# A change to a kernel

A Trainium2 kernel in raw Bass. Each change is traced through the code before it is run; then its result is given, and at the end why.

## The inputs

From the reference program:

~~~python
D_MODEL = 2048
BATCH = 1
SEQ = 256
DEPTH = 1
DEC_BATCH = 8
DEC_SEQ = 8
PAST_LEN = 2048
PAGE_SIZE = 128
D_MIX = 2 * D_MODEL
D_SSM = D_MIX // 2
D_CONV = D_MIX - D_SSM
SSD_HEAD_DIM = 64
SSD_HEADS = D_SSM // SSD_HEAD_DIM
SSD_GROUPS = 4
SSD_REP = SSD_HEADS // SSD_GROUPS
SSD_STATE = 128
SSD_CONV_W = 4
SSD_CHUNK = 128
D_XBC = D_SSM + 2 * SSD_GROUPS * SSD_STATE
CONF_CONV_W = 31
D_FF = 4 * D_MODEL
Z_END = D_SSM
XBC_END = Z_END + D_XBC
DT_END = XBC_END + SSD_HEADS
N_IN = DT_END + 2 * D_CONV
EPS = 1e-6
kernel_name = "hymba_ssd_conformer_sandwich_decoder_step"
_drawn_inputs = setup_inputs
def setup_inputs(seed: int = 0) -> dict:
    key = jax.random.key(seed)
    ks = jax.random.split(key, 24)
    nrm = lambda k, s, sc: jax.random.normal(k, s, jnp.float32) * sc
    dt0 = jnp.exp(jax.random.uniform(ks[8], (DEPTH, SSD_HEADS), jnp.float32) * (math.log(0.1) - math.log(0.001)) + math.log(0.001))
    dt_bias = dt0 + jnp.log(-jnp.expm1(-dt0))
    a_log = jnp.log(jax.random.uniform(ks[9], (DEPTH, SSD_HEADS), jnp.float32, 1.0, 16.0))
    return {
        "x_prompt": nrm(ks[0], (BATCH, SEQ, D_MODEL), 1.0),
        "x_sample": nrm(ks[1], (DEC_BATCH, DEC_SEQ, D_MODEL), 1.0),
        "state_ssm": nrm(ks[2], (DEPTH, DEC_BATCH, SSD_HEADS, SSD_HEAD_DIM, SSD_STATE), 0.3),
        "state_ssd_conv": nrm(ks[3], (DEPTH, DEC_BATCH, SSD_CONV_W - 1, D_XBC), 1.0),
        "state_conformer_conv": nrm(ks[4], (DEPTH, DEC_BATCH, CONF_CONV_W - 1, D_CONV), 0.5),
        "w_in": nrm(ks[5], (DEPTH, D_MODEL, N_IN), D_MODEL ** -0.5),
        "ssd_conv_w": nrm(ks[6], (DEPTH, SSD_CONV_W, D_XBC), SSD_CONV_W ** -0.5),
        "ssd_conv_b": nrm(ks[7], (DEPTH, D_XBC), 0.02),
        "dt_bias": dt_bias,
        "a_log": a_log,
        "d_skip": 1.0 + nrm(ks[10], (DEPTH, SSD_HEADS), 0.1),
        "ssd_norm_w": 1.0 + nrm(ks[11], (DEPTH, D_SSM), 0.05),
        "conf_conv_w": nrm(ks[12], (DEPTH, CONF_CONV_W, D_CONV), CONF_CONV_W ** -0.5),
        "conf_conv_b": nrm(ks[13], (DEPTH, D_CONV), 0.02),
        "conf_norm_w": 1.0 + nrm(ks[14], (DEPTH, D_CONV), 0.05),
        "conf_norm_b": nrm(ks[15], (DEPTH, D_CONV), 0.02),
        "w_out": nrm(ks[16], (DEPTH, D_MIX, D_MODEL), D_MIX ** -0.5),
        "norm_pre_mix": 1.0 + nrm(ks[17], (DEPTH, D_MODEL), 0.05),
        "norm_post_mix": 1.0 + nrm(ks[18], (DEPTH, D_MODEL), 0.05),
        "norm_pre_mlp": 1.0 + nrm(ks[19], (DEPTH, D_MODEL), 0.05),
        "norm_post_mlp": 1.0 + nrm(ks[20], (DEPTH, D_MODEL), 0.05),
        "w_up": nrm(ks[21], (DEPTH, D_MODEL, D_FF), D_MODEL ** -0.5),
        "w_down": nrm(ks[22], (DEPTH, D_FF, D_MODEL), D_FF ** -0.5),
    }
def setup_inputs(seed=0):
    import zlib
    import numpy as np
    out = dict(_drawn_inputs(seed))
    spreads = {}
    factors = {'conf_conv_b': 3.335, 'conf_norm_b': 6.93}
    for name, (base, spread) in spreads.items():
        noise = np.random.default_rng([zlib.crc32(name.encode()), seed]).standard_normal(out[name].shape)
        drawn = base * np.exp(spread * noise) if base else spread * noise
        out[name] = __import__('jax').numpy.asarray(drawn.astype(out[name].dtype))
    for name, factor in factors.items():
        out[name] = (out[name] * factor).astype(out[name].dtype)
    return out
~~~

## The kernel

This version passes the check below. Parts that the changes do not touch are left out, as marked.

~~~python
from contextlib import ExitStack
import numpy as np
import concourse.bass as bass
from concourse import mybir
F32 = mybir.dt.float32
F32R = mybir.dt.float32r
BF16 = mybir.dt.bfloat16
ALU = mybir.AluOpType
ACT = mybir.ActivationFunctionType
ds = bass.ds
P = 128
D = 2048
NT = D // P
SEQ = 256
NB, DS = 8, 8
TOK = SEQ + NB * DS
HEADS, HD, GROUPS, STATE = 32, 64, 4, 128
D_XBC = D + 2 * GROUPS * STATE
NX = D_XBC // P
TAPS, XTAPS = 31, 4
HALO, XHALO = TAPS - 1, XTAPS - 1
D_FF = 4 * D
COL_Z, COL_XBC, COL_DT, COL_GLU = 0, D, D + D_XBC, D + D_XBC + HEADS
# ... lines 24 to 33 left out
R_CONV, R_CB, R_NW, R_NB, R_SSD, R_PREMIX, R_POSTMIX, R_PREMLP, R_POSTMLP, R_XW, R_XB, R_DSKIP = (
    1, 32, 33, 34, 35, 36, 37, 38, 39, 40, 44, 0)
NROW = 45
Q_DT, Q_GLU, Q_XBC, Q_Z, Q_WC, Q_WS, Q_MLP = 0, 1, 17, 29, 37, 45, 53
# ... lines 38 to 42 left out
class Steps:
    def __init__(self, sem):
        self.sem, self.at, self.made = sem, 0, 0
    def inc(self, ins):
        ins.then_inc(self.sem, 1)
        self.at = self.at + 1
        self.made += 1
        return self.at
    def enter(self, i, first, per):
        self.top, self.per, self.first = self.at, per, first
        self.at = (i - first) * per + self.top
        self.made = 0
    def leave(self, turns):
        assert self.made == self.per, (self.made, self.per)
        self.at = self.top + turns * self.per
def build(nc, x_prompt, x_sample, state_ssm, state_ssd_conv, state_conf, w_in, ssd_conv_w, ssd_conv_b,
# ... lines 59 to 61 left out
    with ExitStack() as ctx:
        def sem(name):
            return ctx.enter_context(nc.semaphore(name))
# ... lines 65 to 67 left out
        def place(name, shape, dt=F32, at=None):
            size = int(np.prod(shape[1:])) * (2 if dt == BF16 else 4)
            size = -(-size // 32) * 8
            off = cursor[0] if at is None else at
            if at is None:
                cursor[0] += size
            assert off + size <= 53200, (name, off, size)
            return nc.alloc_sbuf_tensor_at(name, shape, dt, offset=base + 4 * off)
        a_off = 0
        ahi = place("ahi", [P, NT, TOK], F32R)
        alo = place("alo", [P, NT, TOK], F32R)
        raw = place("raw", [P, 4, 4, 256])
        whi = place("whi", [P, 4, 4, 256], F32R)
        wlo = place("wlo", [P, 4, 4, 256], F32R)
        ar = cursor[0]
# ... lines 83 to 86 left out
        xn = place("xn", [P, 3, D], at=ar)
        xt0 = place("xt0", [P, NT, TOK], at=ar + 6144)
        cst = place("cst", [4 * HALO, 2, D], at=ar + 11264)
        sst = place("sst", [NB * XHALO, D_XBC], at=ar + 15360)
        prow = place("prow", [NROW, D], at=ar + 18432)
        prow2 = place("prow2", [XTAPS + 1, D_XBC - D], at=ar + 20480)
# ... lines 93 to 109 left out
        par = place("par", [P, NT, NROW])
        sw = place("sw", [P, NX, XTAPS + 1])
        ident = place("ident", [P, P])
        identb = place("identb", [P, P], BF16)
        ones = place("ones", [P, P])
# ... lines 115 to 124 left out
        rb = place("rb", [P, TOK])
# ... lines 126 to 136 left out
        msum = place("msum", [P, TOK])
        own = cursor[0]
        sqb = place("sqb", [P, 4, TOK])
# ... lines 140 to 145 stand in the diff
        hb = place("hb", [HEADS, 3, TOK], BF16, at=ar + 18432 + 9 * TOK)
        wgt = place("wgt", [P, 2, TOK], at=sm)
        h0 = place("h0", [P, 2, NB, P], at=sm + 640)
# ... lines 149 to 159 left out
        ps = ctx.enter_context(nc.psum_tensor("ps", [P, 8, 512], F32))
        raw_ready = [sem(f"raw_ready{s}") for s in range(4)]
        hi_done, weights_used = sem("hi_done"), sem("weights_used")
        lo_done = [sem(f"lo_done{s}") for s in range(4)]
        ahi_done, act_ready = sem("ahi_done"), sem("act_ready")
        read_act, read_dve = sem("read_act"), sem("read_dve")
        pool_turn, act_turn = sem("pool_turn"), sem("act_turn")
# ... lines 167 to 172 stand in the diff
        par_trans, par_copied, par_done = sem("par_trans"), sem("par_copied"), sem("par_done")
        rooted = sem("rooted")
        ss_done, diag_done, rb_mm, rb_done = sem("ss_done"), sem("diag_done"), sem("rb_mm"), sem("rb_done")
        cst_trans, cst_done, sst_trans, sst_done = (
            sem("cst_trans"), sem("cst_done"), sem("sst_trans"), sem("sst_done"))
        xt_stored, halo_zero = sem("xt_stored"), sem("halo_zero")
        dt_act, dt_dve, dt_trans, dt_ready = sem("dt_act"), sem("dt_dve"), sem("dt_trans"), sem("dt_ready")
# ... lines 180 to 210 left out
        in_k, ssd_k, conf_k, up_k = rows(w_in2, 0), rows(w_out2, 0), rows(w_out2, D), rows(w_up2, 0)
# ... lines 212 to 216 left out
        def v_sample1(t, lo, hi):
            return vx[:, t, PEXT:VLEN].rearrange("p (b j) -> p b j", b=NB)[:, :, lo:hi]
# ... lines 219 to 228 left out
        def _(sp):
            for c in range(2):
                sp.dma_start(xn[:, c, :], x_prompt[0, c * P:(c + 1) * P, :]).then_inc(x_in[c], 16)
            sp.dma_start(xn[0:NB * DS, 2, :], x_sample.rearrange("b s d -> (b s) d")).then_inc(x_in[2], 16)
            def load(src, pair, kq, width=256):
# ... lines 234 to 246 stand in the diff
            with sp.Fori(0, 4) as i:
                body(in_k, Q_Z, (COL_Z + 512 * i, COL_Z + 512 * i + 256), i)
            with sp.Fori(0, 4) as i:
                body(conf_k, Q_WC, (512 * i, 512 * i + 256), i)
            with sp.Fori(0, 4) as i:
                body(ssd_k, Q_WS, (512 * i, 512 * i + 256), i)
            with sp.Fori(0, 4) as q:
# ... lines 254 to 261 left out
        def _(pool):
# ... lines 263 to 289 left out
            for m, one in ((sel, 1.0), (nsel, -1.0)):
                for part in range(3):
                    v = st.inc(pool.affine_select(out=m[:], in_=m[:], compare_op=ALU.not_equal, fill=one,
                                                  base=-HEADS * part, pattern=[[-1, HEADS]],
                                                  channel_multiplier=1))
                    pool.wait_ge(pool_step, v)
            v = st.inc(pool.affine_select(out=blk[:], in_=blk[:], compare_op=ALU.is_ge, fill=0.0, base=-64,
                                          pattern=[[-DS, NB]], channel_multiplier=1))
# ... lines 298 to 303 stand in the diff
            pool.dma_start(sst[:], state_ssd_conv[0].rearrange("b j d -> (b j) d")).then_inc(sst_in, 16)
            pool.dma_start(dcol[:, 0:1], dt_bias.rearrange("o h -> h o")).then_inc(dcol_in, 16)
            pool.dma_start(dcol[:, 1:2], a_log.rearrange("o h -> h o")).then_inc(dcol_in, 16)
            pool.dma_start(s_cc[0, :, 0:HALO - DS, :], state_conf[0, :, DS:HALO, :]).then_inc(old_rows, 16)
            pool.memset(xe[:, :, :, 0:XHALO], 0.0)
            pool.memset(msum[:], 0.0)
            pool.wait_ge(x_trans, NT)
            pool.wait_ge(xt_stored, 16)
            pool.memset(vx[:, :, 0:HALO], 0.0).then_inc(halo_zero, 1)
# ... lines 313 to 323 left out
            def store_v(i):
                pool.wait_ge(vtok_ready, i + 1)
                pool.dma_start(p_cc[0, 0, :, ds(256 * i, 256)], vtok[0:HALO, :]).then_inc(vout, 16)
                pool.dma_start(s_cc[0, :, HALO - DS:HALO, ds(256 * i, 256)], vtok[HALO:VNEW, :]
                               ).then_inc(vout, 16)
            def sum_tile(j):
# ... lines 330 to 333 left out
                st.inc(pool.tensor_tensor(seqs(msum[:, SEQ:TOK]), seqs(msum[:, SEQ:TOK]),
                                          v_sample1(j, 0, DS), ALU.add))
            def split(pair0, i, c):
                pair, kq = pair0 + 2 * i + (c + 2) // 4, (c + 2) % 4
                pool.wait_ge(hi_done, 4 * pair + kq + 1)
                pool.tensor_tensor(wlo[:, kq, :, :], raw[:, kq, :, :], whi[:, kq, :, :].bitcast(F32),
# ... lines 340 to 346 stand in the diff
                split(Q_GLU, i, 6)
                split(Q_GLU, i, 7)
                gather_v(i)
# ... lines 350 to 359 stand in the diff
                    pool.wait_ge(xwt_done, i)
                plain()
# ... lines 362 to 420 left out
            pool.wait_ge(act_ready, 2 * NT)
# ... lines 422 to 433 left out
            pool.dma_start(xr[:], xt_dram.rearrange("p (t n) -> p t n", t=NT)).then_inc(xr_in, 16)
# ... lines 435 to 474 left out
        def _(act):
            def root(out, mean_square):
                act.activation(out, mean_square, ACT.Sqrt, bias=eps[:, 0:1]).then_inc(rooted, 1)
            def expect_root():
                act.activation(eps[0:1, 1:2], eps[0:1, 0:1], ACT.Sqrt)
            def split(pair, kq, width=256):
                act.wait_ge(raw_ready[kq], 16 * (pair + 1))
                if not (isinstance(pair, int) and pair == 0):
                    act.wait_ge(weights_used, 4 * pair + kq - 3)
# ... lines 484 to 489 stand in the diff
                         (R_POSTMLP, norm_post_mlp)):
                act.dma_start(prow[r:r + 1, :], w).then_inc(par_in, 16)
            act.dma_start(prow[R_XW:R_XW + XTAPS, :], ssd_conv_w[0, :, 0:D]).then_inc(par_in, 16)
            act.dma_start(prow[R_XB:R_XB + 1, :], ssd_conv_b[:, 0:D]).then_inc(par_in, 16)
            act.dma_start(dsk[:], d_skip).then_inc(dsk_in, 16)
# ... lines 495 to 500 stand in the diff
                act.wait_ge(x_in[c], 16)
                if c:
                    act.wait_ge(ss_done, c)
# ... lines 504 to 542 stand in the diff
                act.activation(xs[:, 12 * h:12 * h + 12, :], ps[:, 5, 0:288].rearrange("p (t r) -> p t r", t=12),
# ... lines 544 to 550 stand in the diff
                if c == 1:
                    act.wait_ge(dt_dve, 1)
                    act.activation(hw[:, 1, :], hw[:, 2, :], ACT.Exp, scale=-1.0)
                    act.activation(dcol[:, 1:2], dcol[:, 1:2], ACT.Exp).then_inc(dt_act, 1)
                if c == 3:
                    act.wait_ge(dt_dve, 2)
                    act.activation(hw[:, 6, :], hw[:, 5, :], ACT.Exp)
                    act.activation(hw[:, 7, :], hw[:, 4, :], ACT.Exp).then_inc(dt_act, 1)
                if c == 7:
                    act.wait_ge(dt_trans, 1)
# ... lines 561 to 567 stand in the diff
            def v_rows(i):
                act.wait_ge(vt_done, i + 1)
                if not (isinstance(i, int) and i == 0):
                    act.wait_ge(vout, 32 * i)
                act.activation(vtok[:], ps[0:VNEW, 5, 0:256], ACT.Copy).then_inc(vtok_ready, 1)
            def conv_begin(j):
                act.wait_ge(conv_turn, j + 1)
                k = TAPS - 1
                w, b = par[:, j, R_CONV + k:R_CONV + k + 1], par[:, j, R_CB:R_CB + 1]
                act.activation(vacc()[:, 0:SEQ], vx[:, j, k:k + SEQ], ACT.Identity, scale=w, bias=b)
# ... lines 578 to 600 stand in the diff
                if not (isinstance(i, int) and i == 0):
                    act.wait_ge(xconv_done, r - 1)
                    act.wait_ge(xw_ready, r - 1)
                buf = xe[:, p, :, XPEXT:XLEN].rearrange("p n (b j) -> p n b j", b=NB)
                act.activation(buf[:, :, :, 0:XHALO],
                               xs[:, ds(4 * i + 2 * p, 2), :].rearrange("p n (b j) -> p n b j", b=NB), ACT.Copy)
                act.activation(xe[:, p, :, XHALO:XPEXT], ps[:, 2 * p:2 * p + 2, 0:SEQ], ACT.Copy)
                act.activation(buf[:, :, :, XHALO:XSEXT],
                               ps[:, 2 * p:2 * p + 2, SEQ:TOK].rearrange("p n (b j) -> p n b j", b=NB),
                               ACT.Copy).then_inc(read_act, 1)
                act.wait_ge(read_act, 8 + 2 * i + p + 1)
                for n in range(2):
                    t = 4 * i + 2 * p + n
                    last = act.activation(xacc(n)[:, 0:XLEN - XHALO], xe[:, p, n, XHALO:XLEN], ACT.Identity,
                                          scale=sw[:, t, XTAPS - 1:XTAPS], bias=sw[:, t, XTAPS:XTAPS + 1])
# ... lines 616 to 624 left out
            def x_rows(i):
# ... lines 626 to 628 left out
                act.activation(xtok[:], ps[0:XNEW, 5, :], ACT.Copy).then_inc(xtok_ready, 1)
            def xbc(i):
                first = isinstance(i, int) and i == 0
# ... lines 632 to 651 left out
            def z_silu(i, p):
                act.wait_ge(weights_used, 4 * (Q_Z + 2 * i + p) + 4)
# ... lines 654 to 678 left out
            for c in range(8):
                ahead(Q_Z, 3, c)
                if c == 0:
                    act.wait_ge(mean_mm, 1)
                    act.activation(rb[:], ps[:, 4, 0:TOK], ACT.Copy).then_inc(mean_done, 1)
# ... lines 684 to 718 left out
            def wc(i, final=False):
                for j in range(4):
                    T = 4 * i + j
                    first = isinstance(i, int) and i == 0 and j == 0
# ... lines 723 to 775 left out
            for t in range(NT):
                act.wait_ge(gn_done, t // 4 + 1)
                act.wait_ge(weights_used, 4 * Q_WS)
                act.activation(ahi[:, t, :], zg[:, t, :], ACT.Copy, scale=par[:, t, R_SSD:R_SSD + 1]
                               ).then_inc(ahi_done, 1)
# ... lines 781 to 786 left out
            for t in range(NT):
                act.wait_ge(x1_done, t + 1)
                act.activation(ahi[:, t, :], mix[:, t, :], ACT.Copy, scale=par[:, t, R_PREMLP:R_PREMLP + 1]
                               ).then_inc(ahi_done, 1)
            act.wait_ge(hout_out, 16 * NT)
            act.wait_ge(pst_out, 16 * NT)
            def up(q, i, start=False):
                for c in range(8):
# ... lines 795 to 798 left out
                    if c % 4 == 3:
# ... lines 800 to 804 left out
                        act.activation(hhi[:, ds(4 * i + 2 * p, 2), :], hs[:], ACT.Copy).then_inc(hhi_done, 1)
            def down(q, i, last=False):
                for c in range(8):
                    if not (last and c >= 6):
                        ahead(q_down(q), i, c)
                    if c % 4 == 3 and isinstance(q, int) and q == 0:
                        p = c // 4
                        act.wait_ge(weights_used, 4 * (q_down(q) + 2 * i + p) + 4)
# ... lines 813 to 832 left out
            for g in range(4):
# ... lines 834 to 839 left out
                col = slice(512 * g, 512 * g + 512)
# ... lines 841 to 844 left out
            act.wait_ge(xt_stored, 16)
# ... lines 846 to 849 left out
        def _(dve):
            st = Steps(dve_step)
            def split(pair, kq, width=256):
                dve.wait_ge(hi_done, 4 * pair + kq + 1)
                dve.tensor_tensor(wlo[:, kq, :, 0:width], raw[:, kq, :, 0:width],
                                  whi[:, kq, :, 0:width].bitcast(F32), ALU.subtract).then_inc(lo_done[kq], 1)
            def ahead(pair0, i, c, shared=False):
                if shared and c:
# ... lines 858 to 894 stand in the diff
            def row(r):
                return hw[:, r, :]
            def dt_part(c):
                if c == 0:
                    dve.wait_ge(dt_act, 1)
                    chain(dve.scalar_tensor_tensor(out=row(A), in0=row(X), scalar=-1.0, in1=row(X),
                                                   op0=ALU.mult, op1=ALU.max))
# ... lines 902 to 907 left out
                if c == 1:
                    dve.wait_ge(dt_act, 2)
# ... lines 910 to 934 left out
                if c == 4:
                    dve.wait_ge(dt_act, 3)
# ... lines 937 to 953 left out
            def make_v(i):
                dve.wait_ge(weights_used, 4 * (Q_GLU + 2 * i + 1) + 4)
                dve.wait_ge(read_act, i + 1)
                dve.tensor_tensor(v_prompt(2 * i, 2, HALO, PEXT), ps[:, 2:4, 0:SEQ], sg[:, :, 0:SEQ], ALU.mult)
                for n in range(2):
                    last = dve.tensor_tensor(v_sample1(2 * i + n, HALO, SEXT), seqs(ps[:, 2 + n, SEQ:TOK]),
                                             seqs(sg[:, n, SEQ:TOK]), ALU.mult)
                last.then_inc(read_dve, 1)
                dve.wait_ge(read_dve, i + 1)
            CUTS = [30, 30, 26, 22, 18, 13, 9, 4, 0]
            part_at = [0] * 2
            def conv(j, c):
                if c == 0:
                    return
                if c == 1:
                    dve.wait_ge(conv_begun, j + 1)
                acc = (vacc()[:, 0:SEQ], seqs(vacc()[:, SEQ:TOK]))
                for k in range(CUTS[c] - 1, CUTS[c + 1] - 1, -1):
                    src = (vx[:, j, k:k + SEQ], v_sample1(j, k, k + DS))
                    for s in range(2):
                        if k < TAPS - 2:
                            dve.wait_ge(dve_step, part_at[s])
                        ins = dve.scalar_tensor_tensor(
                            out=acc[s] if k else src[s], in0=src[s], scalar=par[:, j, R_CONV + k:R_CONV + k + 1],
                            in1=acc[s], op0=ALU.mult, op1=ALU.add)
                        if k == 0 and s == 1:
                            ins.then_inc(conv_turn, 1)
                        else:
                            part_at[s] = st.inc(ins)
            CONV_STEPS = 2 * (TAPS - 1) - 1
# ... lines 984 to 1003 stand in the diff
                for k in range(XTAPS - 2, -1, -1):
                    for n in range(2):
                        t = 4 * i + 2 * p + n
                        acc = xacc(n)[:, 0:XLEN - XHALO]
                        if k < XTAPS - 2:
# ... lines 1009 to 1061 left out
            dve.reciprocal(rb[:], rb[:]).then_inc(var_root, 1)
# ... lines 1063 to 1065 left out
            for gg in range(4):
                if gg == 0:
                    dve.wait_ge(weights_used, 4 * Q_WC)
# ... lines 1069 to 1071 left out
                dve.tensor_copy(ahi[:, t:t + 4, SEQ:TOK].rearrange("p n (b j) -> p n b j", b=NB),
                                v_sample(t, 4, 0, DS)).then_inc(ahi_done, 4)
                dve.wait_ge(ahi_done, NT + 4 * gg + 4)
                dve.tensor_tensor(alo[:, t:t + 4, 0:SEQ], v_prompt(t, 4, 0, SEQ),
                                  ahi[:, t:t + 4, 0:SEQ].bitcast(F32), ALU.subtract)
                dve.tensor_tensor(alo[:, t:t + 4, SEQ:TOK].rearrange("p n (b j) -> p n b j", b=NB),
                                  v_sample(t, 4, 0, DS),
                                  ahi[:, t:t + 4, SEQ:TOK].bitcast(F32).rearrange("p n (b j) -> p n b j", b=NB),
                                  ALU.subtract).then_inc(act_ready, 4)
            xt3 = ps[:, 4, 0:384].rearrange("p (c h d) -> p c h d", c=3, h=2)
            def wc(i):
                for j in range(4):
                    T = 4 * i + j
                    first = isinstance(i, int) and i == 0 and j == 0
# ... lines 1086 to 1114 left out
                    for b in range(NB):
                        col = P + DS * b + DS - 1
# ... lines 1117 to 1169 left out
            for g in range(4):
                if g:
                    dve.wait_ge(x1_done, 4 * g)
                dve.tensor_tensor(t4[:], mix[:, 4 * g:4 * g + 4, :], rb[:].unsqueeze(1).to_broadcast([P, 4, TOK]),
                                  ALU.mult).then_inc(t4_done, 1)
                dve.wait_ge(t4_done, g + 1)
                for n in range(4):
                    t = 4 * g + n
                    dve.scalar_tensor_tensor(out=mix[:, t, :], in0=t4[:, n, :],
                                             scalar=par[:, t, R_POSTMIX:R_POSTMIX + 1], in1=xr[:, t, :],
                                             op0=ALU.mult, op1=ALU.add).then_inc(x1_done, 1)
                for n in range(4):
                    t = 4 * g + n
                    dve.wait_ge(ahi_done, 3 * NT + t + 1)
                    dve.scalar_tensor_tensor(out=alo[:, t, :], in0=mix[:, t, :],
                                             scalar=par[:, t, R_PREMLP:R_PREMLP + 1],
                                             in1=ahi[:, t, :].bitcast(F32), op0=ALU.mult, op1=ALU.subtract
                                             ).then_inc(act_ready, 1)
            dve.wait_ge(pst_out, 16 * NT)
            rbb = rb2[:].unsqueeze(1).to_broadcast([P, 2, TOK])
            def up(q, i, start=False):
                for c in range(8):
# ... lines 1192 to 1197 left out
                    if c % 4 == 3:
                        p = c // 4
                        n = 8 * q + 2 * i + p
                        dve.wait_ge(weights_used, 4 * (q_up(q) + 2 * i + p) + 4)
                        dve.scalar_tensor_tensor(out=rh[:], in0=gemm_bank(p), scalar=0.0, in1=rbb,
                                                 op0=ALU.max, op1=ALU.mult).then_inc(rh_done, 1)
# ... lines 1204 to 1207 left out
            def down(q, i, last=False):
                for c in range(8):
                    if not (last and c >= 6):
                        ahead(q_down(q), i, c)
                    if c % 4 == 3 and not (isinstance(q, int) and q == 0):
                        p = c // 4
                        dve.wait_ge(weights_used, 4 * (q_down(q) + 2 * i + p) + 4)
# ... lines 1215 to 1235 left out
            dve.reciprocal(rb[:], rb[:]).then_inc(rms_done, 1)
            dve.wait_ge(rms_done, 3)
            dve.wait_ge(read_dve, 40)
            for g in range(4):
                dve.wait_ge(x1_done, NT + 4 * g)
                dve.tensor_tensor(t4[:], ya[:, 4 * g:4 * g + 4, :], rb[:].unsqueeze(1).to_broadcast([P, 4, TOK]),
                                  ALU.mult).then_inc(t4_done, 1)
                dve.wait_ge(t4_done, 4 + g + 1)
                for n in range(4):
                    t = 4 * g + n
                    dve.scalar_tensor_tensor(out=mix[:, t, :], in0=t4[:, n, :],
                                             scalar=par[:, t, R_POSTMLP:R_POSTMLP + 1], in1=mix[:, t, :],
                                             op0=ALU.mult, op1=ALU.add).then_inc(x1_done, 1)
        @block.tensor
        def _(pe):
            def granule(pair, kq, bank, hi, lo, tiles=2):
                pe.wait_ge(lo_done[kq], pair + 1)
                for n in range(tiles):
                    out = ps[:, bank + n, 0:TOK]
                    for k in range(4):
                        kk = 4 * kq + k
                        wh, wl = whi[:, kq, k, n * P:(n + 1) * P], wlo[:, kq, k, n * P:(n + 1) * P]
                        pe.matmul(out, wh, hi[:, kk, :], start=(kk == 0), stop=False)
                        pe.matmul(out, wh, lo[:, kk, :], start=False, stop=False)
# ... lines 1260 to 1300 stand in the diff
                pe.wait_ge(sst_in, 16)
                if h:
                    pe.wait_ge(sst_done, h)
                for t in range(12):
# ... lines 1305 to 1314 stand in the diff
                    last = pe.transpose(ps[:, 4, c * 96:(c + 1) * 96], hst[:, off:off + P], ident[0:96, 0:96])
                last.then_inc(dt_trans, 1)
            def turn_v(i):
                pe.wait_ge(vst_ready, i + 1)
                if isinstance(i, int) and i == 0:
                    pe.wait_ge(sst_done, 2)
                else:
                    pe.wait_ge(vtok_ready, i)
                for n in range(2):
# ... lines 1324 to 1351 stand in the diff
                    pe.wait_ge(vtok_ready, 8)
                else:
                    pe.wait_ge(xtok_ready, i)
                for p in range(2):
                    for n in range(2):
                        last = pe.transpose(ps[0:XNEW, 5, (2 * p + n) * P:(2 * p + n + 1) * P], xw[:, p, n, :],
                                            ident[:])
                last.then_inc(xwt_done, 1)
            def xbc(i):
                first = isinstance(i, int) and i == 0
# ... lines 1362 to 1395 left out
            def scan_front(i, j):
                T = 4 * i + j
                first = isinstance(i, int) and i == 0 and j == 0
# ... lines 1399 to 1447 left out
            def scan_back(i, j):
                T = 4 * i + j
                first = isinstance(i, int) and i == 0 and j == 0
# ... lines 1451 to 1478 left out
            def wc(i):
                first = isinstance(i, int) and i == 0
# ... lines 1481 to 1584 left out
~~~

## The check

Each version is built for the chip and then run in the instruction-level simulator with its race detector on. The run must end, and the outputs must be finite and agree with the reference within bounds. A version can fail by a data race, a semaphore race, a deadlock, NaN or inf, wrong values, a read of memory that it has not written, or a refusal by the build. The simulator fills memory that was never written with NaN and refuses most reads of bytes that still belong to an earlier tile.

## Change 1, to the kernel above

~~~diff
--- before.py
+++ after.py
@@ -140,6 +140,8 @@
         t1 = place("t1", [P, 2, TOK], at=own)
         ss = place("ss", [P, 4], at=own + 640)
         diag = place("diag", [P, 3, P], at=own + 648)
+        pmx = place("pmx", [P, NT], at=own + 1032)
+        prow0 = place("prow0", [1, D], at=2 * NT * TOK + 4096 * 2 + 2048)
         dsk = place("dsk", [1, HEADS], at=sm)
         hw = place("hw", [HEADS, 8, TOK], at=ar + 18432)
         hst = place("hst", [96, TOK], at=ar + 18432 + 8 * TOK)
@@ -167,6 +169,7 @@
         dve_step, pool_step = sem("dve_step"), sem("pool_step")
         x_in = [sem(f"x_in{c}") for c in range(3)]
         dsk_in, dsk_done = sem("dsk_in"), sem("dsk_done")
+        pmx_in, pmx_trans, pmx_done = sem("pmx_in"), sem("pmx_trans"), sem("pmx_done")
         par_in, cst_in, sst_in, dcol_in = sem("par_in"), sem("cst_in"), sem("sst_in"), sem("dcol_in")
         consts = sem("consts")
         x_trans, x_copied, t1_done = sem("x_trans"), sem("x_copied"), sem("t1_done")
@@ -234,13 +237,18 @@
                 if not (isinstance(pair, int) and pair == 0):
                     sp.wait_ge(lo_done[kq], pair)
                 sp.dma_start(raw[:, kq, :, 0:width], src).then_inc(raw_ready[kq], 16)
-            for kq in range(4):
-                load(in_k[:, 4 * kq:4 * kq + 4, COL_DT:COL_DT + P], Q_DT, kq, P)
+            for s in range(12):
+                kq, m = s // 3, s % 3
+                col, width = ((COL_DT, P), (COL_GLU + D, 256), (COL_GLU, 256))[m]
+                if s >= 4:
+                    sp.wait_ge(lo_done[s % 4], s // 4)
+                sp.dma_start(raw[:, s % 4, :, 0:width], in_k[:, 4 * kq:4 * kq + 4, col:col + width]
+                             ).then_inc(raw_ready[s % 4], 16)
             def body(mat, pair0, cols, i):
                 for p in range(2):
                     for kq in range(4):
                         load(mat[:, 4 * kq:4 * kq + 4, ds(cols[p] , 256)], pair0 + 2 * i + p, kq)
-            with sp.Fori(0, 8) as i:
+            with sp.Fori(1, 8) as i:
                 body(in_k, Q_GLU, (COL_GLU + D + 256 * i, COL_GLU + 256 * i), i)
             with sp.Fori(0, 6) as i:
                 body(in_k, Q_XBC, (COL_XBC + 512 * i, COL_XBC + 512 * i + 256), i)
@@ -298,6 +306,7 @@
             pool.wait_ge(pool_step, v)
             pool.affine_select(out=blk[:], in_=blk[:], compare_op=ALU.is_ge, fill=0.0, base=64 + DS - 1,
                                pattern=[[DS, NB]], channel_multiplier=-1).then_inc(consts, 1)
+            pool.wait_ge(x_in[2], 16)
             for h in range(2):
                 pool.dma_start(cst[:, h, :], state_conf[0, 4 * h:4 * h + 4].rearrange("b j d -> (b j) d")
                                ).then_inc(cst_in, 16)
@@ -340,7 +349,7 @@
                                    ALU.subtract).then_inc(lo_done[kq], 1)
             def glu(i):
                 first = isinstance(i, int) and i == 0
-                for c in range(1, 6):
+                for c in range(6 if first else 1, 6):
                     split(Q_GLU, i, c)
                 if not first:
                     store_v(i - 1)
@@ -350,10 +359,11 @@
                 if not first:
                     sum_tile(i - 1)
             glu(0)
-            with pool.Fori(1, 8) as i:
-                st.enter(i, 1, 1)
+            glu(1)
+            with pool.Fori(2, 8) as i:
+                st.enter(i, 2, 1)
                 glu(i)
-                st.leave(7)
+                st.leave(6)
             def gather_x(i, p):
                 pool.wait_ge(read_act, 8 + 2 * i + p + 1)
                 if p == 0 and not (isinstance(i, int) and i == 0):
@@ -484,6 +494,7 @@
                 act.activation(whi[:, kq, :, 0:width], raw[:, kq, :, 0:width], ACT.Copy).then_inc(hi_done, 1)
             def ahead(pair0, i, c):
                 split(pair0 + 2 * i + (c + 2) // 4, (c + 2) % 4)
+            act.dma_start(prow0[:], norm_pre_mix).then_inc(pmx_in, 16)
             act.dma_start(prow[R_CONV:R_CONV + TAPS, :], conf_conv_w[0]).then_inc(par_in, 16)
             for r, w in ((R_CB, conf_conv_b), (R_NW, conf_norm_w), (R_NB, conf_norm_b), (R_SSD, ssd_norm_w),
                          (R_PREMIX, norm_pre_mix), (R_POSTMIX, norm_post_mix), (R_PREMLP, norm_pre_mlp),
@@ -495,6 +506,9 @@
             act.dma_start(prow2[0:XTAPS, :], ssd_conv_w[0, :, D:D_XBC]).then_inc(par_in, 16)
             act.dma_start(prow2[XTAPS:XTAPS + 1, :], ssd_conv_b[:, D:D_XBC]).then_inc(par_in, 16)
             act.wait_ge(consts, 3)
+            expect_root()
+            act.wait_ge(pmx_trans, 1)
+            act.activation(pmx[:], ps[:, 4, 480:480 + NT], ACT.Copy).then_inc(pmx_done, 1)
             for c in range(3):
                 n = P if c < 2 else NB * DS
                 junk = xt0[0:n, :, :].rearrange("p a b -> p (a b)")[:, 0:D]
@@ -504,39 +518,34 @@
                 act.activation(junk, xn[0:n, c, :], ACT.Square, accum_out=ss[0:n, c:c + 1]).then_inc(ss_done, 1)
             act.wait_ge(ss_done, 3)
             act.activation(ss[:, 0:3], ss[:, 0:3], ACT.Sqrt, bias=eps[:, 0:1], scale=1.0 / D).then_inc(rooted, 1)
-            act.wait_ge(par_trans, 1)
-            act.activation(par[:, 0:8, :], ps[:, 5, 0:8 * NROW].rearrange("p (t r) -> p t r", t=8), ACT.Copy)
-            act.activation(par[:, 8:16, :], ps[:, 6, 0:8 * NROW].rearrange("p (t r) -> p t r", t=8), ACT.Copy)
-            act.activation(sw[:, NT:NX, :], ps[:, 6, 360:400].rearrange("p (t r) -> p t r", t=8), ACT.Copy
-                           ).then_inc(par_copied, 1)
-            act.wait_ge(par_copied, 1)
-            act.activation(sw[:, 0:NT, :], par[:, :, R_XW:R_XB + 1], ACT.Copy).then_inc(par_done, 1)
+            def keep_x(t):
+                act.wait_ge(x_trans, t + 1)
+                act.activation(xt0[:, t, :], ps[:, 5 + t % 3, 0:TOK], ACT.Copy).then_inc(x_copied, 1)
+            def first_split(s):
+                split(s // 4, s % 4, P if s % 3 == 0 else 256)
+            for t in range(2):
+                keep_x(t)
             act.wait_ge(rb_mm, 1)
             act.activation(rb[:], ps[:, 4, 0:TOK], ACT.Copy).then_inc(rb_done, 1)
-            split(Q_DT, 0, P)
-            split(Q_DT, 1, P)
-            act.wait_ge(par_done, 1)
-            def keep_x(t):
-                act.wait_ge(x_trans, t + 1)
-                act.activation(xt0[:, t, :], ps[:, t % 4, 0:TOK], ACT.Copy).then_inc(x_copied, 1)
-            keep_x(0)
-            for t in range(NT):
-                if t + 1 < NT:
-                    keep_x(t + 1)
-                act.wait_ge(t1_done, t + 1)
-                act.activation(ahi[:, t, :], t1[:, t % 2, :], ACT.Copy, scale=par[:, t, R_PREMIX:R_PREMIX + 1]
-                               ).then_inc(ahi_done, 1)
-            act.wait_ge(x_copied, NT)
-            act.dma_start(xt_dram.rearrange("p (t n) -> p t n", t=NT), xt0[:]).then_inc(xt_stored, 16)
-            split(Q_DT, 2, P)
-            split(Q_DT, 3, P)
-            split(Q_GLU, 0)
-            split(Q_GLU, 1)
+            act.wait_ge(pmx_done, 1)
+            for g in range(4):
+                for t in range(4 * g, 4 * g + 4):
+                    for u in ((t,) if t % 4 == 0 and t else ()) + ((t + 1,) if t % 4 < 3 else ()):
+                        if u >= 2:
+                            keep_x(u)
+                    act.wait_ge(t1_done, t + 1)
+                    act.activation(ahi[:, t, :], t1[:, t % 2, :], ACT.Copy, scale=pmx[:, t:t + 1]
+                                   ).then_inc(ahi_done, 1)
+                if g == 3:
+                    act.wait_ge(x_copied, NT)
+                    act.dma_start(xt_dram.rearrange("p (t n) -> p t n", t=NT), xt0[:]).then_inc(xt_stored, 16)
+                for m in range(3):
+                    first_split(3 * g + m)
             def conv_states(batch):
                 act.wait_ge(xt_stored, 16)
                 for t in range(2 * batch, 2 * batch + 2):
                     act.wait_ge(cst_trans, t + 1)
-                    act.activation(v_sample1(t, 0, HALO), ps[:, 6 + t % 2, 0:NB * HALO].rearrange(
+                    act.activation(v_sample1(t, 0, HALO), ps[:, 7 - 3 * (t % 2), 0:NB * HALO].rearrange(
                         "p (b j) -> p b j", b=NB), ACT.Copy).then_inc(cst_done, 1)
             def xconv_states(h):
                 act.wait_ge(sst_trans, h + 1)
@@ -544,7 +553,7 @@
                                ACT.Copy).then_inc(sst_done, 1)
             def dt_part(c):
                 if c == 0:
-                    act.wait_ge(weights_used, 4)
+                    act.wait_ge(weights_used, 10)
                     act.wait_ge(dcol_in, 32)
                     act.activation(hw[:, 0, :], ps[0:HEADS, 4, 0:TOK], ACT.Identity, bias=dcol[:, 0:1]
                                    ).then_inc(dt_act, 1)
@@ -561,7 +570,7 @@
                     act.activation(tcol[:], ps[:, 4, 0:288].rearrange("p (c r) -> p c r", c=3), ACT.Copy
                                    ).then_inc(dt_ready, 1)
             def sigmoid(i):
-                act.wait_ge(weights_used, 4 * (Q_GLU + 2 * i) + 4)
+                act.wait_ge(weights_used, 11 if isinstance(i, int) and i == 0 else 4 * (Q_GLU + 2 * i) + 4)
                 if not (isinstance(i, int) and i == 0):
                     act.wait_ge(read_dve, i)
                 act.activation(sg[:], gemm_bank(0), ACT.Sigmoid).then_inc(read_act, 1)
@@ -578,23 +587,38 @@
                 act.activation(seqs(vacc()[:, SEQ:TOK]), v_sample1(j, k, k + DS), ACT.Identity, scale=w,
                                bias=b).then_inc(conv_begun, 1)
             def glu(i):
+                second = isinstance(i, int) and i == 1
                 for c in range(8):
                     ahead(Q_GLU, i, c)
-                    if c == 0 and not (isinstance(i, int) and i == 0):
+                    if c == 0:
                         act.wait_ge(read_dve, i)
                         conv_begin(i - 1)
-                    if isinstance(i, int) and i == 0:
-                        dt_part(c)
+                    if second:
                         conv_states(c)
                         if c in (2, 4):
                             xconv_states(c // 2 - 1)
                     if c == 3:
                         sigmoid(i)
-                    if c == 5 and not (isinstance(i, int) and i == 0):
+                    if c == (7 if second else 5):
                         v_rows(i - 1)
-            glu(0)
-            with act.Fori(1, 8) as i:
+            ahead(Q_GLU, 0, 6)
+            ahead(Q_GLU, 0, 7)
+            act.wait_ge(par_trans, 1)
+            act.activation(par[:, 0:8, :], ps[:, 5, 0:8 * NROW].rearrange("p (t r) -> p t r", t=8), ACT.Copy)
+            act.activation(par[:, 8:16, :], ps[:, 6, 0:8 * NROW].rearrange("p (t r) -> p t r", t=8), ACT.Copy)
+            act.activation(sw[:, NT:NX, :], ps[:, 6, 360:400].rearrange("p (t r) -> p t r", t=8), ACT.Copy
+                           ).then_inc(par_copied, 1)
+            act.wait_ge(par_copied, 1)
+            act.activation(sw[:, 0:NT, :], par[:, :, R_XW:R_XB + 1], ACT.Copy).then_inc(par_done, 1)
+            dt_part(0)
+            dt_part(1)
+            sigmoid(0)
+            dt_part(3)
+            act.wait_ge(par_done, 1)
+            glu(1)
+            with act.Fori(2, 8) as i:
                 glu(i)
+            dt_part(7)
             def xbc_evac(i, p):
                 r = 2 * i + p
                 act.wait_ge(weights_used, 4 * (Q_XBC + r) + 4)
@@ -858,37 +882,34 @@
                     return
                 split(pair0 + 2 * i + (c + 2) // 4, (c + 2) % 4)
             dve.sem_inc(conv_turn, 1)
-            dve.wait_ge(dsk_in, 16)
-            dve.tensor_copy(prow[R_DSKIP:R_DSKIP + 1, :].rearrange("a (h p) -> a h p", p=HD),
-                            dsk[:].unsqueeze(2).to_broadcast([1, HEADS, HD])).then_inc(dsk_done, 1)
             dve.wait_ge(rooted, 1)
             dve.wait_ge(consts, 3)
             dve.wait_ge(dve_step, st.inc(dve.reciprocal(ss[:, 0:3], ss[:, 0:3])))
             for c in range(3):
                 last = dve.tensor_scalar(diag[:, c, :], ident[:], ss[:, c:c + 1], None, ALU.mult)
             last.then_inc(diag_done, 1)
-            split(Q_DT, 0, P)
-            split(Q_DT, 1, P)
             def in_lo(t):
                 dve.wait_ge(ahi_done, t + 1)
-                dve.scalar_tensor_tensor(out=alo[:, t, :], in0=t1[:, t % 2, :],
-                                         scalar=par[:, t, R_PREMIX:R_PREMIX + 1],
+                dve.scalar_tensor_tensor(out=alo[:, t, :], in0=t1[:, t % 2, :], scalar=pmx[:, t:t + 1],
                                          in1=ahi[:, t, :].bitcast(F32), op0=ALU.mult, op1=ALU.subtract
                                          ).then_inc(act_ready, 1)
             dve.wait_ge(rb_done, 1)
-            dve.wait_ge(par_done, 1)
-            for t in range(NT):
-                dve.wait_ge(x_copied, t + 1)
-                if t >= 2:
-                    dve.wait_ge(act_ready, t - 1)
-                dve.tensor_tensor(t1[:, t % 2, :], ps[:, t % 4, 0:TOK], rb[:], ALU.mult).then_inc(t1_done, 1)
-                if t:
-                    in_lo(t - 1)
-            in_lo(NT - 1)
-            split(Q_DT, 2, P)
-            split(Q_DT, 3, P)
-            split(Q_GLU, 0)
-            split(Q_GLU, 1)
+            dve.wait_ge(pmx_done, 1)
+            for g in range(4):
+                for t in range(4 * g, 4 * g + 4):
+                    dve.wait_ge(x_copied, t + 1)
+                    if t >= 2:
+                        dve.wait_ge(act_ready, t - 1)
+                    dve.tensor_tensor(t1[:, t % 2, :], ps[:, 5 + t % 3, 0:TOK], rb[:], ALU.mult
+                                      ).then_inc(t1_done, 1)
+                    if t % 4:
+                        in_lo(t - 1)
+                in_lo(4 * g + 3)
+                for m in range(3):
+                    split((3 * g + m) // 4, (3 * g + m) % 4, P if m == 0 else 256)
+            dve.wait_ge(dsk_in, 16)
+            dve.tensor_copy(prow[R_DSKIP:R_DSKIP + 1, :].rearrange("a (h p) -> a h p", p=HD),
+                            dsk[:].unsqueeze(2).to_broadcast([1, HEADS, HD])).then_inc(dsk_done, 1)
             def chain(ins):
                 dve.wait_ge(dve_step, st.inc(ins))
             X, E, A, S2, CUM, DL, DTE, ECUM = range(8)
@@ -984,20 +1005,23 @@
             def glu(i):
                 for c in range(8):
                     ahead(Q_GLU, i, c, shared=True)
-                    if isinstance(i, int) and i == 0:
-                        dt_part(c)
-                        if c == 7:
-                            dve.wait_ge(halo_zero, 1)
-                            dve.wait_ge(cst_done, NT)
-                    else:
-                        conv(i - 1, c)
+                    conv(i - 1, c)
                     if c == 7:
                         make_v(i)
-            glu(0)
-            with dve.Fori(1, 8) as i:
-                st.enter(i, 1, CONV_STEPS)
+            for c in range(3):
+                dt_part(c)
+            make_v(0)
+            for c in range(3, 7):
+                dt_part(c)
+            dve.wait_ge(par_done, 1)
+            dve.wait_ge(halo_zero, 1)
+            dve.wait_ge(cst_done, 2)
+            glu(1)
+            dve.wait_ge(cst_done, NT)
+            with dve.Fori(2, 8) as i:
+                st.enter(i, 2, CONV_STEPS)
                 glu(i)
-                st.leave(7)
+                st.leave(6)
             def xconv(i, p):
                 dve.wait_ge(xacc_begun, 2 * i + p + 1)
                 last_at = [0] * 2
@@ -1260,41 +1284,70 @@
                         last = pe.matmul(out, wl, hi[:, kk, :], start=False, stop=(kk == NT - 1))
                 last.then_inc(weights_used, 1)
             pe.wait_ge(consts, 3)
-            pe.wait_ge(par_in, 16 * 13)
-            pe.wait_ge(dsk_done, 1)
+            pe.wait_ge(pmx_in, 16)
             for t in range(NT):
-                pe.transpose(ps[:, 5 + t // 8, (t % 8) * NROW:(t % 8 + 1) * NROW], prow[:, t * P:(t + 1) * P],
-                             ident[0:NROW, 0:NROW])
-            for t in range(8):
-                last = pe.transpose(ps[:, 6, 360 + 5 * t:365 + 5 * t], prow2[:, t * P:(t + 1) * P],
-                                    ident[0:XTAPS + 1, 0:XTAPS + 1])
-            last.then_inc(par_trans, 1)
+                last = pe.transpose(ps[:, 4, 480 + t:481 + t], prow0[:, t * P:(t + 1) * P], ident[0:1, 0:1])
+            last.then_inc(pmx_trans, 1)
             for c in range(3):
                 pe.wait_ge(x_in[c], 16)
             def turn_x(t):
-                if t >= 4:
-                    pe.wait_ge(x_copied, t - 3)
-                    pe.wait_ge(t1_done, t - 3)
-                pe.transpose(ps[:, t % 4, 0:P], xn[:, 0, t * P:(t + 1) * P], ident[:])
-                pe.transpose(ps[:, t % 4, P:SEQ], xn[:, 1, t * P:(t + 1) * P], ident[:])
-                pe.transpose(ps[:, t % 4, SEQ:TOK], xn[0:64, 2, t * P:(t + 1) * P], ident[0:64, 0:64]
+                if t >= 3:
+                    pe.wait_ge(x_copied, t - 2)
+                    pe.wait_ge(t1_done, t - 2)
+                b = 5 + t % 3
+                pe.transpose(ps[:, b, 0:P], xn[:, 0, t * P:(t + 1) * P], ident[:])
+                pe.transpose(ps[:, b, P:SEQ], xn[:, 1, t * P:(t + 1) * P], ident[:])
+                pe.transpose(ps[:, b, SEQ:TOK], xn[0:64, 2, t * P:(t + 1) * P], ident[0:64, 0:64]
                              ).then_inc(x_trans, 1)
-            for t in range(4):
+            for t in range(3):
                 turn_x(t)
             pe.wait_ge(diag_done, 1)
             pe.matmul(ps[:, 4, 0:P], ones[:], diag[:, 0, :], start=True, stop=True)
             pe.matmul(ps[:, 4, P:SEQ], ones[:], diag[:, 1, :], start=True, stop=True)
             pe.matmul(ps[:, 4, SEQ:TOK], ones[:], diag[:, 2, 0:64], start=True, stop=True).then_inc(rb_mm, 1)
-            for t in range(4, NT):
+            def first_piece(s):
+                kq, m, slot = s // 3, s % 3, s % 4
+                bank, tiles = ((4, 1), (0, 2), (2, 2))[m]
+                pe.wait_ge(lo_done[slot], s // 4 + 1)
+                for n in range(tiles):
+                    out = ps[:, bank + n, 0:TOK]
+                    for k in range(4):
+                        kk = 4 * kq + k
+                        wh, wl = whi[:, slot, k, n * P:(n + 1) * P], wlo[:, slot, k, n * P:(n + 1) * P]
+                        pe.matmul(out, wh, ahi[:, kk, :], start=(kk == 0), stop=False)
+                        pe.matmul(out, wh, alo[:, kk, :], start=False, stop=False)
+                        last = pe.matmul(out, wl, ahi[:, kk, :], start=False, stop=(kk == NT - 1))
+                last.then_inc(weights_used, 1)
+            for t in range(3, 8):
                 turn_x(t)
+            pe.wait_ge(rb_done, 1)
+            for kq in range(4):
+                pe.wait_ge(act_ready, 4 * kq + 4)
+                for m in range(3):
+                    first_piece(3 * kq + m)
+                if kq < 2:
+                    for t in range(8 + 4 * kq, 12 + 4 * kq):
+                        turn_x(t)
+                if kq == 2:
+                    pe.wait_ge(par_in, 16 * 13)
+                    pe.wait_ge(dsk_done, 1)
+                    pe.wait_ge(x_copied, NT)
+                    pe.wait_ge(t1_done, NT)
+                    for t in range(NT):
+                        pe.transpose(ps[:, 5 + t // 8, (t % 8) * NROW:(t % 8 + 1) * NROW], prow[:, t * P:(t + 1) * P],
+                                     ident[0:NROW, 0:NROW])
+                    for t in range(8):
+                        last = pe.transpose(ps[:, 6, 360 + 5 * t:365 + 5 * t], prow2[:, t * P:(t + 1) * P],
+                                            ident[0:XTAPS + 1, 0:XTAPS + 1])
+                    last.then_inc(par_trans, 1)
             def turn_conv_states(batch):
-                pe.wait_ge(par_done, 1)
+                pe.wait_ge(dt_act, 1)
                 pe.wait_ge(cst_in, 32)
                 for t in range(2 * batch, 2 * batch + 2):
                     if t >= 2:
                         pe.wait_ge(cst_done, t - 1)
                     for h in range(2):
-                        last = pe.transpose(ps[:, 6 + t % 2, h * 120:h * 120 + 120], cst[:, h, t * P:(t + 1) * P],
+                        last = pe.transpose(ps[:, 7 - 3 * (t % 2), h * 120:h * 120 + 120], cst[:, h, t * P:(t + 1) * P],
                                             ident[0:120, 0:120])
                     last.then_inc(cst_trans, 1)
             def turn_xconv_states(h):
@@ -1305,10 +1358,6 @@
                     last = pe.transpose(ps[:, 5, t * 24:t * 24 + 24], sst[:, (12 * h + t) * P:(12 * h + t + 1) * P],
                                         ident[0:24, 0:24])
                 last.then_inc(sst_trans, 1)
-            pe.wait_ge(rb_done, 1)
-            for kq in range(4):
-                pe.wait_ge(act_ready, 4 * kq + 4)
-                granule(Q_DT, kq, 4, ahi, alo, tiles=1)
             def turn_dt():
                 pe.wait_ge(dt_dve, 3)
                 for c, off in enumerate((0, P, TOK - P)):
@@ -1324,28 +1373,25 @@
                     last = pe.transpose(ps[0:VNEW, 5, n * P:(n + 1) * P], vst[:, n, :], ident[:])
                 last.then_inc(vt_done, 1)
             def glu(i):
-                first = isinstance(i, int) and i == 0
+                second = isinstance(i, int) and i == 1
                 for p in range(2):
-                    if first:
-                        pe.wait_ge(x_copied, NT)
-                    elif p == 0:
+                    if p == 0:
                         pe.wait_ge(read_act, i)
                     else:
                         pe.wait_ge(read_dve, i)
                     for kq in range(4):
                         granule(Q_GLU + 2 * i + p, kq, 2 * p, ahi, alo)
                         c = 4 * p + kq
-                        if first:
+                        if second:
                             turn_conv_states(c)
-                        if first and c in (2, 4):
-                            turn_xconv_states(c // 2 - 1)
-                        if first and c == 6:
-                            turn_dt()
-                        if not first and p == 1 and kq == 0:
+                            if c in (2, 4):
+                                turn_xconv_states(c // 2 - 1)
+                        if c == (6 if second else 4):
                             turn_v(i - 1)
-            glu(0)
-            with pe.Fori(1, 8) as i:
+            glu(1)
+            with pe.Fori(2, 8) as i:
                 glu(i)
+            turn_dt()
             def turn_xw(i):
                 pe.wait_ge(xw_ready, 2 * i + 2)
                 if isinstance(i, int) and i == 0:
~~~

### Trace

1. Hunks in order.
- `place`: adds `pmx` at own+1032 and `prow0` at word 20480. New semaphores are `pmx_in`, `pmx_trans`, `pmx_done`.
- SP: 12 interleaved pieces s, slot s%4, content kq=s//3; the GLU loop starts at 1.
- Pool: waits `x_in[2]`; `glu(0)` keeps splits 6 and 7; `glu(1)` is peeled, loop 2..7.
- ACT: `prow0` DMA, `pmx` copy, x copies in banks 5..7, grouped splits. `par` copies come later, then `dt_part(0)`, `dt_part(1)`, `sigmoid(0)`, `dt_part(3)`. State copies move into `glu(1)`, `dt_part(7)` after the loop.
- DVE: grouped t1/lo work, late D-skip copy, `make_v(0)` between dt parts, states awaited around `glu(1)`.
- PE: `prow0` turned into bank 4 columns 480..495, `first_piece`, par transposes after kq=2, conv states in banks 7/4, `turn_dt` after the loop.

2. Does `prow0` damage weights? `ahi`+`alo` take 10240 words, `raw` 10240..14335, `whi` 14336..18431, `wlo` 18432..22527. `prow0` is 20480..22527, that is `wlo` slots 2 and 3 on partition 0. The first DVE write of slot 2 is piece 2, after `dve.wait_ge(pmx_done, 1)`. That follows ACT's wait on `pmx_trans`, hence the PE reads. Ordered.

3. Is `pmx` free? `t1` is own..640, `ss` 640..648, `diag` 648..1032, `pmx` 1032..1048. `sqb` covers own..1280 and is a later tenant; its first use is not printed. `sm` is not printed either.

4. Bank 4 early: each `pmx` transpose takes [1,128] fp32 to [128,1], ending at column 496, inside 512. The diag matmuls write bank 4 after `diag_done`, which follows `rooted`. ACT issued the `pmx` copy before that Sqrt, and the Trainium skill's PSUM page says the ScalarE queue is strict FIFO. The `rooted` increment also waits on later squares, so the copy is behind it. Piece 0 writes bank 4 after `rb_done`.

5. Piece numbering: split(s//4, s%4) waits `raw_ready[s%4]` for 16*(s//4+1). DVE waits `hi_done` s+1. ACT requires `weights_used` >= s-3 for s>=4. Piece 11 needs 8, the release of piece 7 in slot 3. Widths: 128 for s%3==0 on SP, ACT and DVE. `first_piece` reads `slot` for weights and kk=4*kq+k for activations. Gate columns go to banks 0,1 and value columns to 2,3, as in `body`. Each slot ends at `lo_done`=3. Pair 3 continues with 4, and pool's increment for slot 0 follows `hi_done` 13, hence `weights_used` 9.

6. Accumulation: `start=(kk == 0)` fires once per bank. By the PSUM page of the Trainium skill it here clears the `has_written` bits of a whole bank, not the data; each of banks 0..4 holds one open group, and between pieces PE writes only banks 5,6,7. No group is cleared.

7. Can x transposes and pieces block each other? `turn_x(3)` needs `x_copied` 1 and `t1_done` 1. `turn_x(7)` needs 5 of each, met at t=4 of g=1 after splits 0..2, which wait on no PE piece. After kq=0, `weights_used`=3; splits 3..5 need at most 2. `turn_x(11)` needs 9, met at t=8. After kq=1 the count is 6; splits 6..8 need at most 5, and `turn_x(15)` needs 13, met at t=12. `keep_x` covers 2,3 in g=0, then 4..7, 8..11, 12..15. Free of a cycle.

8. Par transposes sit after piece 8, `weights_used`=9. `dsk_done` needs DVE past splits 9..11, whose ACT half needs at most 8. `x_copied` and `t1_done` at 16 free banks 5,6. PE then reaches pieces 9..11 while ACT does pair 3 slots 0,1 (thresholds 9,10).

9. `hw` at ar+18432 lies over `prow` and part of `prow2`; `hst` lies over `prow2`. ACT writes `hw` in `dt_part(0)` after `par_trans`; DVE follows `dt_act`. The last DT piece is s=9, so `wait_ge(weights_used, 10)` is exact. `sigmoid(0)` needs s=10, giving 11, also exact. `make_v(0)` needs 12.

10. `make_v(0)` loses the halo and cst waits. Does it write bytes in use? `vx` rows are 286+304=590 words; its placement is left out. If it begins at `ar`, tiles 0,1 cover ar..ar+1180, inside `xn` and short of `xt0` at ar+6144. All `xn` transposes precede the increment to 12. Columns 30..285 and sample rows 30..37 are disjoint from the memset and state copies.

11. Do the DT handshakes close? ACT runs 0, 1, sigmoid, 3; DVE runs 0, 1, 2, `make_v(0)`, 3... `make_v(0)` needs `read_act` 1, issued before ACT's part 3. DVE part 4 needs `dt_act` 3, from ACT part 3. DVE part 7 is no longer called; the tail of that function is left out, but the old PE used the result after c=6 on `dt_dve` 3.

12. `glu(1)`: PE c=0 uses pool's slot 0 split, then turns states 0,1 after `dt_act` 1. This protects bank 4, and also bank 5 since the par copies precede it on ACT. ACT copies them, `cst_done`=2, and DVE starts its shared split for c=0, which PE needs at c=2. ACT's `conv_begin(0)` uses k=30, requiring only `make_v(0)`; DVE taps 29..0 follow `halo_zero` and `cst_done` 2. Tile 1 is convolved in `glu(2)`, after `cst_done` 16.

13. Late in `glu(1)`: `turn_v(0)` at c=6 needs `sst_done` 2, given at ACT c=4. ACT's `v_rows(0)` at c=7 comes after `conv_states(7)`, which needs PE c=7, hence pair 4 slot 3. Pool splits that at c=5, before blocking in `store_v(0)`. The pair 5 pieces behind `store_v(0)` are needed by PE only in `glu(2)`.

14. Loops: `CONV_STEPS`=59 steps are made in the peeled `glu(1)`, then 6 turns from 2; pool's single step per trip fits likewise. `turn_dt` reuses bank 4 after t=15 was read: PE passed `read_act` 2 and more, which ACT issues after `conv_states(7)` or in later trips. `read_act` 3 in any case follows it. `hst` now lives through `glu(2..7)`. Whether `vacc`, `vst` or `vtok` overlays `cst`, `sst`, `hw` or `hst` is decided in left-out lines.

15. Weighing: no printed chain fails. The riskiest new access is `make_v(0)` into `vx` before the halo and state work, closed by `dve.wait_ge(weights_used, ...)` at 12. The hidden placements of the convolution buffers, whose first use now overlaps the state and DT work, remain the main risk, as a data race. The forecast is a pass.

Verdict before the run: it passes the check (chance of passing: 77 in 100).

### Result

The version passed the check. It also gave the right result on a Trainium2 chip.

## Why change 1 passed

A near version failed with a data race:

~~~text
RaceCondition: Single-core race (core 0)
WRITE(prow0_111) without proper synchronization with prior op WRITE(ident_81) which is Pool instruction #5, but this WRITE is only synchronized with Pool instructions through #4. The current op is SDMA packets on HWDGE queue of Activation (qActDynamicHW) engines 0 (#0 on engine 0).
Prior Instruction I-615 :  PL Memset out=[dt.float32@ident_81_set:[[128, 128], [1, 128]]] mode=Const constant=0 
[cut]
~~~

From that version to this one (the hunks that bear on the fault; 5 others are left out):

~~~diff
--- before.py
+++ after.py
@@ -142,5 +142,5 @@
         diag = place("diag", [P, 3, P], at=own + 648)
         pmx = place("pmx", [P, NT], at=own + 1032)
-        prow0 = place("prow0", [1, D], at=ar + 20480 + 1024)
+        prow0 = place("prow0", [1, D], at=2 * NT * TOK + 4096 * 2 + 2048)
         dsk = place("dsk", [1, HEADS], at=sm)
         hw = place("hw", [HEADS, 8, TOK], at=ar + 18432)
~~~

The easiest place to break is `prow0`: ACT issues `act.dma_start(prow0[:], norm_pre_mix)` with no wait before it, ahead of `act.wait_ge(consts, 3)`. Its bytes must therefore have no other early writer.

The line that keeps this right is `at=2 * NT * TOK + 4096 * 2 + 2048`. That is words 20480..22527, exactly slots 2 and 3 of `wlo` (18432..22527). The first later writer is DVE's split of piece 2. It comes after `dve.wait_ge(pmx_done, 1)`, which follows `pmx_trans`, the PE reads and `pe.wait_ge(pmx_in, 16)`.

The near version put the row at `ar + 20480 + 1024`. With `ar` = 22528, that starts where `prow2` ends (`ar + 21504`) and runs 2048 words, to `ar + 23552`. The message shows that this range reached `ident`: the WRITE of `prow0_111` was not synchronized with Pool instruction #5, the memset I-615. Where `ident` starts is not printed; the message supplies the overlap.

The rule comes from the code and the message: a DMA's destination must be ordered with every other writer of those bytes, and this DMA waits for nothing. The near version's five other differences are not printed here, so nothing is claimed about them. The final version passed in the simulator and gave the right result on the chip.

The trace in hindsight. The forecast was right. Step 2 decided it: it computed `prow0` as 20480..22527 inside `wlo` and found the order through `pmx_done`.

Step 14 is false in "PE passed `read_act` 2 and more, which ACT issues after `conv_states(7)`". `read_act` 2 comes from `sigmoid(1)` at c = 3 of `glu(1)`, before `conv_states(7)` at c = 7. `read_act` 3, from `glu(2)`, is the first one behind it, and PE waits for 7 in its last trip.

Steps 3, 10, 11 and 14 rested partly on left-out lines: the first use of `sqb`, the base of `vx`, the tail of DVE's `dt_part`, and the placement of the convolution buffers. Step 10's base at `ar` was a guess. The pass settles these doubts for this version.

To carry over. When a new DMA is issued ahead of every wait on its queue, compute its full destination range, start plus length, and list every buffer it touches. Then name the semaphore chain to each other writer, including initial memsets.
